# A change to a kernel

A Trainium2 kernel in Tile. Each change is traced through the code before it is run; then its result is given, and at the end why.

## The inputs

From the reference program:

~~~python
D_MODEL = 2048
BATCH = 1
SEQ = 1024
DEPTH = 1
D_MIX = D_MODEL
RWKV_W = D_MIX // 2
HGRN_W = D_MIX - RWKV_W
RWKV_HEAD = 64
RWKV_HEADS = RWKV_W // RWKV_HEAD
HGRN_EXPAND = 128
HGRN_HEADS = HGRN_W // HGRN_EXPAND
HGRN_DV = HGRN_W // HGRN_HEADS
DECAY_LORA = 96
A_LORA = 96
CHUNK = 64
NORM_EPS = 1e-6
LNX_EPS = 64e-5
N_RWKV_COLS = 4 * RWKV_W + DECAY_LORA + A_LORA
N_HGRN_COLS = 4 * HGRN_W
N_IN = N_RWKV_COLS + N_HGRN_COLS
kernel_name = "hymba_rwkv7_hgrn2_layer"
_first_inputs = setup_inputs
_narrow_inputs = setup_inputs
_drawn_inputs = setup_inputs
def setup_inputs(seed: int = 0) -> dict:
    key = jax.random.key(seed)
    ks = jax.random.split(key, 20)
    f32 = jnp.float32
    nrm = lambda k, s, sc: (jax.random.normal(k, s, f32) * sc)
    return {
        "x": nrm(ks[0], (BATCH, SEQ, D_MODEL), 1.0),
        "norm_g": 1.0 + nrm(ks[1], (DEPTH, D_MODEL), 0.02),
        "w_in": nrm(ks[2], (DEPTH, D_MODEL, N_IN), D_MODEL ** -0.5),
        "mu": jax.random.uniform(ks[3], (DEPTH, N_RWKV_COLS), f32, 0.0, 1.0),
        "w0": jax.random.uniform(ks[4], (DEPTH, RWKV_W), f32, -4.0, 0.0),
        "w2": nrm(ks[5], (DEPTH, DECAY_LORA, RWKV_W), 0.1),
        "a0": nrm(ks[6], (DEPTH, RWKV_W), 0.1),
        "a2": nrm(ks[7], (DEPTH, A_LORA, RWKV_W), 0.1),
        "k_k": 0.85 + nrm(ks[8], (DEPTH, RWKV_W), 0.02),
        "k_a": 1.0 + nrm(ks[9], (DEPTH, RWKV_W), 0.02),
        "r_k": nrm(ks[10], (DEPTH, RWKV_HEADS, RWKV_HEAD), 0.1),
        "lnx_w": 1.0 + nrm(ks[11], (DEPTH, RWKV_W), 0.02),
        "lnx_b": nrm(ks[12], (DEPTH, RWKV_W), 0.01),
        "hgrn_norm_g": 1.0 + nrm(ks[13], (DEPTH, HGRN_W), 0.02),
        "lb_param": nrm(ks[14], (DEPTH + 1, HGRN_W), 0.1),
        "w_out": nrm(ks[15], (DEPTH, D_MIX, D_MODEL), D_MIX ** -0.5),
        "final_g": 1.0 + nrm(ks[16], (D_MODEL,), 0.02),
    }
def setup_inputs(seed=0):
    import zlib
    import numpy as np
    out = dict(_first_inputs(seed))
    spreads = {}
    factors = {'a0': 4.554,
     'k_k': 8.0,
     'k_a': 8.0,
     'lnx_w': 8.0,
     'lnx_b': 8.0,
     'hgrn_norm_g': 7.459,
     'final_g': 2.899}
    for name, (base, spread) in spreads.items():
        noise = np.random.default_rng([zlib.crc32(name.encode()), seed]).standard_normal(out[name].shape)
        drawn = base * np.exp(spread * noise) if base else spread * noise
        out[name] = __import__('jax').numpy.asarray(drawn.astype(out[name].dtype))
    for name, factor in factors.items():
        out[name] = (out[name] * factor).astype(out[name].dtype)
    return out
def setup_inputs(seed=0):
    out = dict(_narrow_inputs(seed))
    wider = {'k_k': 11.39,
     'k_a': 3.76,
     'lnx_w': 5.09,
     'lnx_b': 10.34,
     'hgrn_norm_g': 4.25,
     'final_g': 3.26}
    for name, times in wider.items():
        mean = out[name].mean()
        out[name] = (mean + times * (out[name] - mean)).astype(out[name].dtype)
    return out
def setup_inputs(seed=0):
    import zlib
    import numpy as np
    out = dict(_drawn_inputs(seed))
    spreads = {}
    factors = {}
    for name, (base, spread) in spreads.items():
        noise = np.random.default_rng([zlib.crc32(name.encode()), seed]).standard_normal(out[name].shape)
        drawn = base * np.exp(spread * noise) if base else spread * noise
        out[name] = __import__('jax').numpy.asarray(drawn.astype(out[name].dtype))
    for name, factor in factors.items():
        out[name] = (out[name] * factor).astype(out[name].dtype)
    return out
~~~

## The kernel

This version passes the check below. Parts that the changes do not touch are left out, as marked.

~~~python
import math
from functools import partial
from contextlib import ExitStack
import numpy as np
import concourse.bass as bass
import concourse.tile as tile
from concourse import mybir
F32 = mybir.dt.float32
F32R = mybir.dt.float32r
U8 = mybir.dt.uint8
AF = mybir.ActivationFunctionType
ALU = mybir.AluOpType
AX = mybir.AxisListType
P = 128
T = 1024
D = 2048
W = 1024
HT = 512
NK = D // P
NP = 8
LORA = 96
C0 = math.exp(-0.5)
NORM_EPS = 1e-6
LNX_EPS = 64e-5
R0, K0, V0, G0, WD0, AD0 = 0, W, 2 * W, 3 * W, 4 * W, 4 * W + LORA
HQ0 = 4 * W + 2 * LORA
HF0, HI0, HG0 = HQ0 + W, HQ0 + 2 * W, HQ0 + 3 * W
VMU, VW0, VA0, VKK, VKA, VRK, VLW, VLB, VHN, VLP, VMWD, VMAD, NVEC = (
    0, 32, 40, 48, 56, 64, 72, 80, 88, 96, 112, 113, 114,
)
CID, CPK, CBO, CRS, CIQ, NCST = 0, 128, 384, 512, 1024, 1280
LEVELS = (1, 2, 4, 8, 16, 32)
def shape_constants():
# ... lines 34 to 47 left out
    u = np.arange(64)
    for l, b in enumerate(LEVELS):
        lo = 2 * b * (u // b)
        m[:, P + 64 * l : P + 64 * (l + 1)] = (p[:, None] >= lo) & (p[:, None] < lo + b)
    return c, m
class Layer:
    def __init__(self, ctx, tc):
        self.tc, self.nc = tc, tc.nc
        self.cp = ctx.enter_context(tc.tile_pool(name="const", bufs=1))
        self.ps = ctx.enter_context(tc.tile_pool(name="ps", bufs=1, space=bass.MemoryType.PSUM))
        self.dr = ctx.enter_context(tc.tile_pool(name="dr", bufs=1, space=bass.MemoryType.DRAM))
    def constants(self, cst, msk, vecs, ng):
        nc, cp = self.nc, self.cp
        self.cst = cp.tile([P, CIQ], F32, name="cst")
        self.csrc = cst
        self.msk = cp.tile([P, P + 64 * len(LEVELS)], U8, name="msk")
        self.vec = cp.tile([P, NVEC], F32, name="vec")
        nc.sync.dma_start(out=self.vec, in_=vecs)
        nc.sync.dma_start(out=self.cst[:, CID : CID + P], in_=cst[:, CID : CID + P])
        self.msrc = msk
        self.ident = self.cst[:, CID : CID + P]
        self.ng = cp.tile([P, NK], F32, name="ng")
        nc.sync.dma_start(out=self.ng, in_=ng)
    def derived(self):
        nc, cp, v = self.nc, self.cp, self.vec
        self.omu = cp.tile([P, 34], F32, name="omu")
        nc.vector.tensor_scalar(self.omu[:, 0:32], v[:, VMU : VMU + 32], -1.0, 1.0, op0=ALU.mult, op1=ALU.add)
        nc.vector.tensor_scalar(self.omu[:, 32:34], v[:, VMWD : VMWD + 2], -1.0, 1.0, op0=ALU.mult, op1=ALU.add)
        self.hw0 = cp.tile([P, NP], F32, name="hw0")
        self.ha0 = cp.tile([P, NP], F32, name="ha0")
        self.hka = cp.tile([P, NP], F32, name="hka")
        self.oka = cp.tile([P, NP], F32, name="oka")
        self.hhn = cp.tile([P, NP], F32, name="hhn")
# ... lines 81 to 84 left out
        mx = cp.tile([P, NP], F32, name="lbmx")
        e = cp.tile([P, 2, NP], F32, name="lbe")
# ... lines 87 to 92 left out
        lb = cp.tile([P, NP], F32, name="lb")
        nc.vector.tensor_tensor(lb, e[:, 0, :], mx, op=ALU.mult)
        self.fm = cp.tile([P, NP], F32, name="fm")
        self.fc = cp.tile([P, NP], F32, name="fc")
        nc.vector.tensor_scalar(self.fm, lb, -0.5, 0.5, op0=ALU.mult, op1=ALU.add)
        nc.vector.tensor_tensor(self.fc, lb, self.fm, op=ALU.add)
    def scan_state(self, ctx):
        nc = self.nc
        self.sp = ctx.enter_context(self.tc.tile_pool(name="scan", bufs=1))
        sp = self.sp
        mf = sp.tile([P, P + 64 * len(LEVELS)], F32, name="mf", tag="BK")
        nc.sync.dma_start(out=mf, in_=self.msrc)
        nc.gpsimd.tensor_copy(self.msk, mf)
        self.rstate = [self.dr.tile([P, 64], F32, name=f"rstate{i}") for i in range(NP)]
        self.hstate = [self.dr.tile([P, P], F32, name=f"hstate{i}") for i in range(NP)]
        self.ones = sp.tile([P, P], F32R, name="ones")
        nc.vector.tensor_copy(self.ones, self.cst[:, CBO : CBO + P])
        self.carry = sp.tile([P, 34], F32, name="carry")
        self.AT = sp.tile([P, 4, P], F32, name="AT")
        self.Ep = sp.tile([P, 8, 65], F32, name="Ep")
        self.YG = None
        self.TT = sp.tile([P, 8, P], F32, name="TT")
        self.LH = sp.tile([P, 8, 2, P], F32, name="LH")
        PX = sp.tile([P, 8, 64], F32, name="PX")
# ... lines 117 to 120 left out
    def psum(self, tag, bufs):
        return self.ps.tile([P, 512], F32, name=tag, tag=tag, bufs=bufs)
    def pg(self):
        return self.psum("g", 2)
    def pm(self):
        return self.psum("m", 3)
    def pc(self):
        return self.psum("c", 3)
    def tmp(self, name, bufs=1, n=HT, parts=P, tag=None):
        return self.sp.tile([parts, n], F32, name=name, tag=tag or name, bufs=bufs)
    def col_tile(self, name):
        return self.ap.tile([P, HT + 1], F32, name=name, tag="a", bufs=AB)
    def halves(self, name, src, tags=(None, None)):
        shape = list(src.shape)
        return tuple(self.sp.tile(shape, F32R, name=name + n, tag=t or name + n) for n, t in zip("hl", tags))
    def product(self, ps, w, x):
        pairs = [(a, b) for a, b in ((0, 0), (0, 1), (1, 0)) if a < len(w)]
        for n, (a, b) in enumerate(pairs):
            self.nc.tensor.matmul(ps, lhsT=w[a], rhs=x[b], start=n == 0, stop=n == len(pairs) - 1)
    def shifted(self, dst, ps, col, mu, half, rows=P):
        nc = self.nc
        s = self.col_tile("shift")
        if half == 0:
            nc.gpsimd.memset(s[:rows, 0:1], 0.0)
        else:
            nc.gpsimd.tensor_copy(s[:rows, 0:1], self.carry[:rows, col : col + 1])
        nc.scalar.activation(s[:rows, 1:], ps[:rows, :], AF.Copy, scale=mu[:rows])
# ... lines 148 to 151 left out
        if half == 0:
            nc.gpsimd.tensor_copy(self.carry[:rows, col : col + 1], s[:rows, HT : HT + 1])
    def rwkv_evac(self, which, i, half, ps, t):
        nc = self.nc
        mu = self.vec[:, VMU + 8 * which + i : VMU + 8 * which + i + 1]
        yield from self.shifted(t, ps, 8 * which + i, mu, half)
        if which == 3:
            yield
            th = self.tmp("th", 2)
            nc.scalar.activation(th, t, AF.Tanh, scale=0.5)
            yield
            nc.vector.scalar_tensor_tensor(t, th, 1.0, t, op0=ALU.add, op1=ALU.mult)
    def lora_evac(self, which, half, ps, t, parts):
        yield from self.shifted(t, ps, 32 + which, self.vec[:, VMWD + which : VMWD + which + 1], half, LORA)
        yield
        if which == 0:
            self.nc.scalar.activation(t, t, AF.Tanh)
        yield from self.halving(*parts, t)
    def halving(self, hi, lo, src):
        self.nc.scalar.copy(hi, src)
        yield
        self.nc.vector.tensor_tensor(lo, src, hi.bitcast(F32), op=ALU.subtract)
    def later(self, steps, lane):
        yield from range(steps)
        yield from lane
    def hgrn_evac(self, which, i, ps, t):
        nc = self.nc
        if which == 0:
            f, k = t
            th = self.tmp("th", 2)
# ... lines 182 to 186 left out
            nc.vector.tensor_scalar(k, f, -1.0, 1.0, op0=ALU.mult, op1=ALU.add)
        elif which == 1:
            nc.scalar.copy(t[:, :, :, 0:64], ps.rearrange("p (c x t) -> p c x t", c=4, x=2))
        elif which == 2:
            nc.scalar.copy(t, ps)
        else:
            th = self.tmp("th", 2)
            nc.scalar.activation(th, ps, AF.Tanh, scale=0.5)
# ... lines 195 to 197 left out
    def hgrn_scan(self, i, half, f, k, q, v, g, y):
# ... lines 199 to 212 left out
        AT = self.AT
# ... lines 214 to 233 left out
        for l in range(1, 8):
# ... lines 235 to 246 left out
            nt = self.sp.tile([P, n], F32, name=f"tot{b}")
# ... lines 248 to 253 left out
            for c in range(nch):
                for x in (0, 1) if b < 64 else (0,):
                    nc.tensor.matmul(
                        pl[hp[x], c * 64 : (c + 1) * 64],
                        lhsT=k[:, c * P + 64 * x : c * P + 64 * x + 64],
                        rhs=qp[:, cs[c]].rearrange("p (n e j) -> p n e j", e=2, j=b)[:, :, 1, :],
                        start=True,
                        stop=True,
                    )
            if b < 64:
                m = self.msk[:, P + 64 * l : P + 64 * (l + 1)]
                nc.vector.copy_predicated(
                    AT.rearrange("p c (n e j) -> p c n e j", e=2, j=b)[:, :, :, 1, :],
                    m.rearrange("p (n j) -> p n j", j=b).unsqueeze(1).broadcast_to([P, nch, 64 // b, b]),
                    pl[:, 0:256].rearrange("p (c n j) -> p c n j", c=nch, j=b),
                )
            else:
                nc.scalar.copy(AT[0:64, :, 64:P], pl[0:64, 0:256].rearrange("p (c j) -> p c j", c=nch))
            yield from range(H03)
        pk = self.pm()
        for c in range(nch):
            nc.tensor.transpose(pk[:, cs[c]], k[:, cs[c]], ident)
        kt = self.tmp("hkt", tag="hq")
        nc.scalar.copy(kt, pk)
        yield from range(H04)
        psu = self.pm()
        for c in range(nch):
            nc.tensor.matmul(psu[:, cs[c]], lhsT=kt[:, cs[c]], rhs=vt[:, cs[c]], start=True, stop=True)
        st = self.sp.tile([P, 5, P], F32, name="hst")
        states = [st[:, c, :] for c in range(5)]
        if half == 0:
            nc.gpsimd.memset(states[0], 0.0)
        else:
            nc.sync.dma_start(out=states[0], in_=self.hstate[i])
        for c in range(nch):
            nc.vector.scalar_tensor_tensor(
                states[c + 1], states[c], tot[:, c : c + 1], psu[:, cs[c]], op0=ALU.mult, op1=ALU.add
            )
        yield from range(H05)
        po = self.pm()
        for c in range(nch):
            nc.tensor.matmul(po[:, cs[c]], lhsT=AT[:, c, :], rhs=vt[:, cs[c]], start=True, stop=False)
            nc.tensor.matmul(po[:, cs[c]], lhsT=qp[:, cs[c]], rhs=states[c], start=False, stop=True)
        if half == 0:
            self.nc.sync.dma_start(out=self.hstate[i], in_=states[4])
        ss = self.tmp("hss", 1, 8)
        sq = self.tmp("th", 2)
        for c in range(nch):
            nc.scalar.activation(sq[:, cs[c]], po[:, cs[c]], AF.Square, accum_out=ss[:, c : c + 1])
        nc.gpsimd.tensor_scalar(ss[:, 0:nch], ss[:, 0:nch], 1.0 / P, NORM_EPS, op0=ALU.mult, op1=ALU.add)
        nc.gpsimd.tensor_tensor(ss[:, 4 : 4 + nch], ss[:, 0:nch], self.mhalf[:, 0:nch], op=ALU.pow)
        yield from range(H06)
        on = self.tmp("on", tag="hv")
        for c in range(nch):
            nc.scalar.activation(on[:, cs[c]], po[:, cs[c]], AF.Copy, scale=ss[:, 4 + c : 5 + c])
        yield from range(H07)
        pt = self.pm()
        for c in range(nch):
            nc.tensor.transpose(pt[:, cs[c]], on[:, cs[c]], ident)
        yt = self.tmp("yt", tag="hf")
        nc.vector.scalar_tensor_tensor(yt, pt, self.hhn[:, i : i + 1], g, op0=ALU.mult, op1=ALU.mult)
        self.nc.sync.dma_start(out=y, in_=yt)
    def rwkv_front(self, i, k, thwd, adm, wh, got):
        nc, sp, cst = self.nc, self.sp, self.cst
        one = lambda tile_, off=0: tile_[:, off + i : off + i + 1]
        ch = lambda x: x.rearrange("p (c t) -> p c t", t=64)
        hp = (slice(0, 64), slice(64, P))
        kk = self.tmp("kk", tag="kk")
        nc.scalar.activation(kk, k, AF.Copy, scale=one(self.vec, VKK))
        ksq = self.tmp("ksq")
        nc.scalar.activation(ksq, kk, AF.Square)
        yield from range(F00)
        pz = self.pm()
        self.product(pz, [w[:, 0, :] for w in wh], thwd)
        thw = self.tmp("th", 2)
        nc.scalar.activation(thw, pz, AF.Tanh, scale=0.5, bias=one(self.hw0))
        pn = self.pm()
        for j in range(4):
            nc.tensor.matmul(
                pn[:, 2 * j : 2 * j + 2], lhsT=ksq[:, P * j : P * j + P], rhs=cst[:, CBO : CBO + P : 64],
                start=True, stop=True,
            )
        yield from range(F01)
        nc.vector.tensor_scalar_add(thw, thw, 1.0)
        if self.YG is None:
            self.YG = sp.tile([P, 2, HT], F32, name="Y", tag="L")
        G = self.YG[:, 1, :]
        nc.vector.tensor_tensor_scan(G, cst[:, CRS : CRS + HT], thw, initial=0.0, op0=ALU.mult, op1=ALU.add)
        yield from range(F02)
        pz = self.pm()
        self.product(pz, [w[:, 1, :] for w in wh], adm)
        tha = self.tmp("tha", tag="ksq")
        nc.scalar.activation(tha, pz, AF.Tanh, scale=0.5, bias=one(self.ha0))
        D2 = self.tmp("D2", 2, 8)
        for h in (0, 1):
            for e in (0, 1):
                nc.vector.tensor_scalar(D2[hp[h], e:8:2], pn[hp[e], h:8:2], 1e-24, -2.0, op0=ALU.max, op1=ALU.mult)
        nc.vector.reciprocal(D2, D2)
        yield from range(F03)
        Em = self.tmp("Em")
        nc.scalar.activation(Em, G, AF.Exp, scale=0.5 * C0)
        km = self.tmp("km")
        nc.scalar.activation(km, tha, AF.Identity, scale=one(self.hka), bias=one(self.oka))
        yield from range(F04)
        nc.vector.tensor_tensor(km, km, k, op=ALU.mult)
        yield from range(F05)
        ab = k
        nc.vector.scalar_tensor_tensor(ab, tha, 1.0, kk, op0=ALU.add, op1=ALU.mult)
        yield from range(F05)
        BK = sp.tile([P, 8, P], F32, name="BK")
        for x, flip in ((ab, 0), (km, 1)):
            for h in (0, 1):
                nc.vector.tensor_tensor(BK[hp[h], :, hp[h ^ flip]], ch(x)[hp[h]], ch(Em)[hp[h]], op=ALU.mult)
                yield from range(F06)
        got["front"] = kk, km, G, D2, BK
    def rwkv_scan(self, i, half, r, v, g, got, lsc, xsc, y):
        nc, sp, ident, cst = self.nc, self.sp, self.ident, self.cst
        Ep, TT, LH = self.Ep, self.TT, self.LH
        one = lambda tile_, off=0: tile_[:, off + i : off + i + 1]
        ch = lambda x: x.rearrange("p (c t) -> p c t", t=64)
        hp = (slice(0, 64), slice(64, P))
        X = sp.tile([P, 9, P], F32, name="Xs")
        for h in (0, 1):
            if half == 0:
                nc.gpsimd.memset(X[hp[h], 0, hp[h]], 0.0)
            else:
                nc.sync.dma_start(out=X[hp[h], 0, hp[h]], in_=self.rstate[i][hp[h], :])
        for h in (0, 1):
            nc.gpsimd.memset(LH[hp[1 - h], :, 0, hp[h]], 0.0)
        while "front" not in got:
            yield
        kk, km, G, D2, BK = got.pop("front")
        nc.scalar.activation(Ep[:, :, 1:65], ch(G), AF.Exp, scale=-0.5 * C0)
        yield from range(R00)
        for h in (0, 1):
            nc.gpsimd.tensor_tensor(LH[hp[h], :, 1, hp[h]], ch(r)[hp[h]], Ep[hp[h], :, 1:65], op=ALU.mult)
        for h in (0, 1):
            nc.vector.tensor_tensor(LH[hp[h], :, 0, hp[h]], ch(kk)[hp[h]], Ep[hp[h], :, 0:64], op=ALU.mult)
            yield from range(R07)
        PA = sp.tile([P, 8, 64], F32, name="PA", tag="PA")
        PR = sp.tile([P, 8, P], F32, name="PR", tag="PR")
        yield from range(R08)
        for q in range(4):
            pp = self.pm()
            for c in (2 * q, 2 * q + 1):
                nc.tensor.matmul(
                    pp[:, (c % 2) * 256 : (c % 2 + 1) * 256], lhsT=BK[:, c, :], rhs=LH[:, c].rearrange("p x n -> p (x n)"),
                    start=True, stop=True,
                )
# ... lines 403 to 417 left out
        for b in (0, 1):
            for h in (0, 1):
                nc.sync.dma_start(
                    out=lsc[b, :, h].rearrange("c s t -> s c t"),
                    in_=PA[64 * h + 32 * b : 64 * h + 32 * b + 32, :, 32 * b : 32 * b + 32],
                )
        L = sp.tile([P, 32, 32], F32, name="L", tag="L")
        nc.sync.dma_start(
            out=L.rearrange("p s t -> p (s t)"),
            in_=lsc.rearrange("b c h s t -> (b c h) (s t)").unsqueeze(0).broadcast_to([4, 32, 1024]),
        )
        Xi = sp.tile([P, 8, 32], F32, name="X")
# ... lines 430 to 449 left out
        self.product(pb, [self.ones], rh)
        bv = self.tmp("bv", tag="PA")
        nc.vector.tensor_tensor(bv, pb, v, op=ALU.mult)
        nc.scalar.activation(bv, bv, AF.Identity, bias=one(self.vec, VLB))
        yield from range(R12)
        BKt = sp.tile([P, 8, P], F32, name="BKt")
# ... lines 456 to 465 left out
        w = sp.tile([P, 16, 32], F32, name="Xw")
# ... lines 467 to 472 left out
        for k in range(15, -1, -1):
            n = 32 - 2 * k
            w = sp.tile([P, 8, 2, 32], F32, name="Xw")
# ... lines 476 to 479 left out
            nc.vector.tensor_reduce(Xi[:, :, 2 * k : 2 * k + 2].unsqueeze(3), w[:, :, :, 0:n], axis=AX.X, op=ALU.add)
            yield from range(1 if k >= 8 else 2)
        nc.sync.dma_start(
            out=xsc.rearrange("b c h (q s) t -> q (b c h) (s t)", q=4), in_=Xi.rearrange("p s t -> p (s t)")
        )
        Xc = sp.tile([P, 8, 32], F32, name="Xc", tag="X")
        for b in (0, 1):
            nc.sync.dma_start(out=Xc[64 * b : 64 * b + 64], in_=xsc[b].rearrange("c h s t -> (h s) c t"))
        yield from range(R14)
        Xt = Xc[0:64]
        Xr = sp.tile([P, 8, 32], F32, name="Xr", tag="Xw")
# ... lines 491 to 493 left out
        for b in (0, 1):
            for h in (0, 1):
                to = 64 * h + 32 * b
                (nc.gpsimd.tensor_copy if b == h else nc.scalar.copy)(
                    TT[to : to + 32, :, to : to + 32], Xr[64 * b + 32 * h : 64 * b + 32 * h + 32]
                )
# ... lines 500 to 505 left out
        Y1 = sp.tile([P, 8, 32], F32, name="Y1", tag="X")[64:P]
# ... lines 507 to 519 left out
        self.YG = sp.tile([P, 2, HT], F32, name="Y", tag="L")
        Y = self.YG[:, 0, :].rearrange("p (j n) -> p j n", j=4)
        for c in range(8):
            j, e = c // 2, c % 2
            wc = Ep[:, c, 64:65]
            ps, py = self.pc(), self.pc()[:, 0:P]
            nc.tensor.matmul(ps[:, 0:P], lhsT=LH[:, c, 0, :], rhs=X[:, c, :], start=True, stop=True)
            nc.tensor.matmul(py, lhsT=LH[:, c, 1, :], rhs=X[:, c, :], start=True, stop=False)
            R = sp.tile([P, P], F32, name="R")
            nc.scalar.copy(R, ps[:, 0:P])
            SW = sp.tile([P, 64], F32, name="SW")
            for h in (0, 1):
                nc.gpsimd.tensor_scalar_mul(SW[hp[h], :], X[hp[h], c, hp[h]], wc[hp[h]])
            yield from range(R18)
            pu = ps[:, P : 2 * P]
            nc.tensor.matmul(pu, lhsT=TT[:, c, :], rhs=R, start=True, stop=True)
            nc.vector.tensor_scalar_mul(X[hp[0], c, hp[0]], pu[hp[0], hp[0]], D2[hp[0], c : c + 1])
            nc.scalar.activation(X[hp[1], c, hp[1]], pu[hp[1], hp[1]], AF.Copy, scale=D2[hp[1], c : c + 1])
            yield from range(R19)
            if c < 7 or half == 0:
                pq = ps[:, 2 * P : 3 * P]
                nc.tensor.matmul(pq, lhsT=BKt[:, c, :], rhs=X[:, c, :], start=True, stop=True)
                for h in (0, 1):
                    nc.vector.scalar_tensor_tensor(
                        X[hp[h], c + 1, hp[h]], pq[hp[h], hp[h]], wc[hp[h]], SW[hp[h], :], op0=ALU.mult, op1=ALU.add
                    )
            nc.tensor.matmul(py, lhsT=PR[:, c, :], rhs=X[:, c, :], start=False, stop=True)
            for h in (0, 1):
                nc.scalar.copy(Y[hp[e], j, hp[h]], py[hp[h], hp[h]])
            yield from range(R20)
        if half == 0:
            for h in (0, 1):
                nc.sync.dma_start(out=self.rstate[i][hp[h], :], in_=X[hp[h], 8, hp[h]])
        self.queue("norm", self.rwkv_norm(i, Y, bv, g, y))
    def rwkv_norm(self, i, Y, bv, g, y):
        nc, ident = self.nc, self.ident
        one = lambda tile_, off=0: tile_[:, off + i : off + i + 1]
        Yg = Y.rearrange("p j (h n) -> p (j h) n", h=2)
        st = self.sp.tile([P, 3, 8], F32, name="gn")
        nc.vector.tensor_reduce(st[:, 0, :].unsqueeze(2), Yg, axis=AX.X, op=ALU.add)
        nc.gpsimd.tensor_scalar_mul(st[:, 0, :], st[:, 0, :], 1.0 / 64)
        yield from range(N00)
        nc.vector.tensor_tensor(Yg, Yg, st[:, 0, :].unsqueeze(2).broadcast_to([P, 8, 64]), op=ALU.subtract)
        sq = self.tmp("th", 2)
        nc.scalar.activation(sq.rearrange("p (j n) -> p j n", j=4), Y, AF.Square)
        yield from range(N01)
        nc.vector.tensor_reduce(st[:, 1, :].unsqueeze(2), sq.rearrange("p (g n) -> p g n", n=64), axis=AX.X, op=ALU.add)
        nc.gpsimd.tensor_scalar(st[:, 1, :], st[:, 1, :], 1.0 / 64, LNX_EPS, op0=ALU.mult, op1=ALU.add)
        nc.gpsimd.tensor_tensor(st[:, 2, :], st[:, 1, :], self.mhalf, op=ALU.pow)
        yield from range(N02)
        nc.vector.tensor_tensor(Yg, Yg, st[:, 2, :].unsqueeze(2).broadcast_to([P, 8, 64]), op=ALU.mult)
        yield from range(N03)
        pt = self.pm()
        for j in range(4):
            nc.tensor.transpose(pt[:, j * P : (j + 1) * P], Y[:, j, :], ident)
        yt = self.tmp("yr", tag="PR")
        nc.vector.scalar_tensor_tensor(yt, pt, one(self.vec, VLW), bv, op0=ALU.mult, op1=ALU.add)
        nc.vector.scalar_tensor_tensor(yt, yt, 0.5, g, op0=ALU.mult, op1=ALU.mult)
        self.nc.sync.dma_start(out=y, in_=yt)
    def split(self, hi, lo, src, high=None, low=None):
        (high or self.nc.scalar.copy)(hi, src)
        (low or self.nc.vector).tensor_tensor(lo, src, hi.bitcast(F32), op=ALU.subtract)
    def weights(self, blocks):
        self.plan, self.part = [], 0
        self.raws, self.parts, self.lows = [], [], []
        for w, col, n in blocks:
            ks = PART // max(n, P)
            self.plan += [(w, col, n, k, ks) for k in range(0, NK, ks)]
    def load(self, upto):
        nc, wp, plan = self.nc, self.wp, self.plan
        while len(self.raws) * 2 < min(upto, len(plan)):
            w, col, n, k, ks = plan[len(self.raws) * 2]
            raw = wp.tile([P, 2 * ks, PART // ks], F32, name="raw", bufs=RAWB)
            nc.sync.dma_start(
                out=raw[:, :, 0:n],
                in_=w[k * P : (k + 2 * ks) * P, col : col + n].rearrange("(k p) c -> p k c", p=P),
            )
            self.raws.append(raw)
    def halve(self, upto, pool=False):
        nc, wp, plan = self.nc, self.wp, self.plan
        while len(self.parts) < min(upto, len(plan)):
# ... lines 601 to 604 left out
            else:
                hi = wp.tile([P, ks, PART // ks], F32R, name="whi", bufs=WB)
                lo = wp.tile([P, ks, PART // ks], F32R, name="wlo", bufs=WB)
            raw = self.raws[m // 2][:, m % 2 * ks : (m % 2 + 1) * ks, 0:n]
            nc.scalar.copy(hi[:, :, 0:n], raw)
            self.lows.append(partial(
                (nc.gpsimd if pool else nc.vector).tensor_tensor,
                lo[:, :, 0:n], raw, hi[:, :, 0:n].bitcast(F32), op=ALU.subtract,
            ))
            self.parts.append((hi, lo))
    def lower(self):
        for low in self.lows:
            low()
        self.lows = []
    def feed(self):
        self.load(self.part + DAHEAD)
        self.halve(self.part + SAHEAD)
        self.part += 1
        return self.parts[self.part - 1]
    def gemm(self, xs, evac, refill=None, last=False):
        nc = self.nc
        n = self.plan[self.part][2]
        ps = self.pg()
        for kk in range(NK):
# ... lines 629 to 637 left out
            if kk == 0:
                self.flush()
            if refill and (kk if last else kk >= NK - YL):
                next(refill)
            self.step()
# ... lines 643 to 646 left out
    def tile_product(self, ps, x, a, hi, lo, first, last):
        mm, ts = self.nc.tensor.matmul, slice(a * P, (a + 1) * P)
        mm(ps, lhsT=x[:, 0, ts], rhs=hi, start=first, stop=False)
        mm(ps, lhsT=x[:, 0, ts], rhs=lo, start=False, stop=False)
        mm(ps, lhsT=x[:, 1, ts], rhs=hi, start=False, stop=last)
    def out_gemm(self, xs, half, refill=None, last=False):
        _, col, n, _, ks = self.plan[self.part]
        self.odd = not self.odd
        ps = [t()[:, 0:n] for t in ((self.pg, self.pg, self.pc, self.pc) if self.odd else (self.pm, self.pm, self.pm, self.pc))]
        for kk in range(NK):
            if kk % ks == 0:
                hi, lo = self.feed()
            for a in range(4):
# ... lines 660 to 664 left out
                self.step()
            if refill and (kk if last else kk >= NK - YL):
                next(refill)
        if last and refill:
            next(refill)
        self.evac = lambda: self.queue("out", self.out_cols(half, col, ps))
    def out_last(self, xs, half, out):
        _, col, n, _, ks = self.plan[self.part]
# ... lines 673 to 686 left out
    def step(self):
        for lane in list(self.scans):
            todo = self.scans[lane]
            if next(todo[0], self) is self:
                todo.pop(0)
                if not todo:
                    del self.scans[lane]
    def queue(self, lane, scan):
        where = self.held if self.hold and lane == "out" else self.scans
        where.setdefault(lane, []).append(scan)
    def drain(self, lane):
        for scan in self.scans.pop(lane, []):
            for _ in scan:
                pass
    def release(self):
        for lane, todo in self.held.items():
            self.scans.setdefault(lane, []).extend(todo)
        self.held = {}
    def flush(self):
        if self.evac:
            self.evac()
        self.evac = None
    def rstd(self, ss, n, count):
        nc = self.nc
        nc.gpsimd.tensor_scalar(ss, ss, 1.0 / count, NORM_EPS, op0=ALU.mult, op1=ALU.add)
        nc.gpsimd.tensor_tensor(ss, ss, self.mhalf[:, 0:n], op=ALU.pow)
    def start(self, xp, x, constants, xs):
# ... lines 714 to 716 left out
        ss = self.cp.tile([P, 4, 2], F32, name="xss")
        rs = self.cp.tile([P, 4], F32, name="xrs")
        xr = xp.tile([P, 4, D], F32, name="xr")
        sq = xp.tile([P, 2, D // 2], F32, name="sq")
# ... lines 721 to 728 left out
        def square(a):
            xa, xb = (xr[:, a, c] for c in halves)
            nc.scalar.activation(sq[:, 0, :], xa, AF.Square, accum_out=ss[:, a, 0:1])
            nc.vector.scalar_tensor_tensor(
                sq[:, 1, :], xb, 1.0, xb, op0=ALU.mult, op1=ALU.mult, accum_out=ss[:, a, 1:2]
            )
            nc.gpsimd.tensor_tensor(rs[:, a : a + 1], ss[:, a, 0:1], ss[:, a, 1:2], op=ALU.add)
            self.rstd(rs[:, a : a + 1], 1, D)
        def scale(g, e):
            for a in (2 * g, 2 * g + 1):
                xa, r = xr[:, a, (halves[0], slice(1024, 1536), slice(1536, D))[e]], rs[:, a : a + 1]
                if e == 1:
                    nc.scalar.activation(xa, xa, AF.Copy, scale=r)
                else:
                    (nc.gpsimd if e else nc.vector).tensor_scalar_mul(xa, xa, r)
        self.mhalf = self.cp.tile([P, 8], F32, name="mhalf")
        nc.gpsimd.memset(self.mhalf, -0.5)
        z = xp.tile([P, HT], mybir.dt.bfloat16, name="z")
# ... lines 747 to 750 left out
        ps = self.pg()
# ... lines 752 to 754 left out
        for t in range(2 * NK + PREP):
            if t < 2 * NK:
# ... lines 757 to 761 left out
                if t in SQUARE:
                    square(2 + SQUARE.index(t))
                for n, u in enumerate(SCALE):
                    if t == u:
                        scale(*divmod(n, 3))
                if g == 0:
                    xs.append(self.xp.tile([P, 2, HT], F32R, name="xs", tag="xs", bufs=NK))
# ... lines 769 to 787 left out
    def prep_ahead(self, x, ng, half, dst):
        nc = self.nc
        xv = x[half * HT : (half + 1) * HT, :].rearrange("(a p) d -> p a d", p=P)
        ss = self.cp.tile([P, 4, 4], F32, name="xsa")
        for a in range(4):
            for b in range(4):
                xr = self.col_tile("xr")[:, 0:HT]
                nc.sync.dma_start(out=xr, in_=xv[:, a, b * HT : (b + 1) * HT])
                yield from range(A00)
                nc.scalar.activation(xr, xr, AF.Square, accum_out=ss[:, b, a : a + 1])
                yield from range(A01)
        rs = self.cp.tile([P, 4], F32, name="xra")
        nc.vector.tensor_reduce(rs.unsqueeze(2), ss.rearrange("p b a -> p a b"), axis=AX.X, op=ALU.add)
        self.rstd(rs, 4, D)
        for k in range(NK):
            xr = self.col_tile("xr")[:, 0:HT].rearrange("p (a d) -> p a d", a=4)
            nc.sync.dma_start(out=xr, in_=xv[:, :, k * P : (k + 1) * P])
            yield from range(A02)
            nc.vector.tensor_tensor(xr, xr, rs.unsqueeze(2).broadcast_to([P, 4, P]), op=ALU.mult)
            yield from range(A03)
# ... lines 808 to 814 left out
    def refill(self, src, xs):
        nc, wp = self.nc, self.wp
        got = []
        self.refilling = True
        for k in range(-YL, NK):
            while len(got) < min(k // 2 + YB, NK // 2):
                t = wp.tile([P, 2, HT], F32, name="raw", bufs=RAWB)
                for e in range(2):
                    nc.sync.dma_start(out=t[:, e, :], in_=src[2 * len(got) + e])
                got.append(t)
            if k >= 0:
                x = self.xp.tile([P, 2, HT], F32R, name="xs", tag="xs", bufs=NK)
                high = nc.vector.tensor_copy if k % 4 == 3 else None
                low = nc.gpsimd if k % 4 != 1 else None
                self.split(x[:, 0, :], x[:, 1, :], got[k // 2][:, k % 2, :], high, low)
                xs.append(x)
            self.refilling = k < NK - 1
            yield
    def out_evac(self, j, ps):
        ot = self.col_tile("ot")[:, 0:HT]
        self.nc.scalar.copy(ot, ps)
        self.queue("out", self.out_rows(j, ot))
    def out_rows(self, j, ot):
        nc = self.nc
# ... lines 839 to 853 left out
    def out_square(self, half, a, col, n):
        nc, (h, ss) = self.nc, self.hs[half]
        sq = self.op.tile([P, HT], F32, name="sq", bufs=2)
        j = self.nss[half][a]
        self.nss[half][a] += 1
        nc.scalar.activation(sq[:, 0:n], h[a][:, col : col + n], AF.Square, accum_out=ss[:, a, j : j + 1])
    def out_gain(self, half, a, col, n):
        hc = self.hs[half][0][a][:, col : col + n]
        self.nc.vector.tensor_tensor(hc, hc, self.fg[:, col : col + n], op=ALU.mult)
    def out_add(self, half, a, col, ps):
        hc = self.hs[half][0][a][:, col : col + ps.shape[-1]]
        self.nc.vector.tensor_tensor(hc, hc, ps, op=ALU.add)
    def out_cols(self, half, col, ps):
        n = ps[0].shape[-1]
        for a in range(4):
            self.out_add(half, a, col, ps[a])
            yield
        for a in range(4):
            self.out_square(half, a, col, n)
            yield
        for a in range(4):
            self.out_gain(half, a, col, n)
            yield
    def out_load(self, x, half):
        nc, op = self.nc, self.op
        h = [op.tile([P, D], F32, name="h", bufs=4) for _ in range(4)]
        self.hs.append((h, op.tile([P, 4, 8], F32, name="oss", bufs=2)))
        for a in range(4):
            row = half * HT + a * P
            (nc.gpsimd if half else nc.sync).dma_start(out=h[a], in_=x[row : row + P, :])
            yield
    def out_store(self, out, half, a, last):
        nc, (h, ss) = self.nc, self.hs[half]
        rs = self.op.tile([P, 1], F32, name="hrs", bufs=4)
        nc.vector.tensor_reduce(rs, ss[:, a, 0 : self.nss[half][a]], axis=AX.X, op=ALU.add)
        self.rstd(rs, 1, D)
        yield
        yield
        yield
        row = half * HT + a * P
        if last < D:
            hc = h[a][:, last:]
            nc.vector.scalar_tensor_tensor(hc, hc, rs, self.fg[:, last:], op0=ALU.mult, op1=ALU.mult)
        for e, c in ((1, slice(0, D // 2)), (0, slice(D // 2, last))):
            if e:
                nc.scalar.activation(h[a][:, c], h[a][:, c], AF.Copy, scale=rs)
            else:
                nc.vector.tensor_scalar_mul(h[a][:, c], h[a][:, c], rs)
            c = slice(c.start, c.start + D // 2)
            nc.sync.dma_start(out=out[row : row + P, c], in_=h[a][:, c])
        yield
    def out_finish(self, out, half):
        for a in range(4):
            yield from self.out_store(out, half, a, D)
OWAIT = 23
H00 = 12
H01 = 1
H02 = 3
H03 = 1
H04 = 3
H05 = 2
H06 = 3
H07 = 3
F00 = 1
F01 = 1
F02 = 2
F03 = 1
F04 = 2
F05 = 2
F06 = 2
R00 = 1
R07 = 1
R08 = 2
R09 = 2
R10 = 1
R11 = 15
R12 = 1
R13 = 0
R14 = 15
R15 = 1
R16 = 3
R17 = 4
R18 = 1
R19 = 2
R20 = 1
N00 = 3
N01 = 3
N02 = 3
N03 = 4
A00 = 13
A01 = 1
A02 = 10
A03 = 6
A04 = 1
PART = 512
LAST = 256
LASTK = PART // LAST
RAWB = 5
WB = 4
KH = 4
DAHEAD = 8
SAHEAD = 3
PREP = 5
SQUARE = (4, 6)
SCALE = (0, 5, 0, 11, 20, 14)
SPLIT = (2, 4, 8, 11)
WARM = 27
AB = 7
YB = 5
YL = 8
OPEN = 4
AHEAD = 1
def layer_kernel(tc, x, w_in, w2, a2, w_out, final_g, ng, vecs, cst, msk, out):
    nc = tc.nc
    with ExitStack() as ctx:
        ctx.enter_context(tc.manual_schedule())
        L = Layer(ctx, tc)
        L.xp = ctx.enter_context(tc.tile_pool(name="xs", bufs=1))
        L.wp = ctx.enter_context(tc.tile_pool(name="w", bufs=1))
        L.scans, L.held, L.hold, L.evac, L.hs = {}, {}, False, None, []
        L.nss = [4 * [0], 4 * [0]]
        L.refilling = False
        ysc = [[L.dr.tile([P, HT], F32, name=f"y{h}_{j}") for j in range(NK)] for h in (0, 1)]
        xsc = [L.dr.tile([P, HT], F32, name=f"x1_{k}") for k in range(NK)]
        orders = []
        for half in (0, 1):
            order = []
            for i in range(NP):
                rw = [("rwkv", o + i * P, P, w, i) for w, o in ((1, K0), (0, R0), (2, V0), (3, G0))]
                if i == 0:
                    rw[2:2] = [("lora", WD0, LORA, 0, i), ("lora", AD0, LORA, 1, i)]
                hg = [("hgrn", o + i * P, P, w, i) for w, o in enumerate((HF0, HQ0, HI0, HG0))]
                order += rw + hg
            orders.append(order)
        wide = [(w_out, c, HT) for c in range(0, D, HT)]
        L.weights(
            [(w_in, col, n) for order in orders for _, col, n, _, _ in order]
            + [(w_out, j * P, P) for j in range(OPEN)] + wide[OPEN * P // HT :]
            + wide[:-1] + [(w_out, D - HT, HT - LAST), (w_out, D - LAST, LAST)]
        )
        L.ap = ctx.enter_context(tc.tile_pool(name="cols", bufs=1))
        xs = []
        with tc.tile_pool(name="x", bufs=1) as xp:
            first = [L.start(xp, x, partial(L.constants, cst, msk, vecs, ng), xs)]
        with ExitStack() as sctx:
            L.scan_state(sctx)
            for half in (0, 1):
                nxt = []
                lora, got = {}, {}
                def rates(i, got):
                    got["wa"] = L.sp.tile([LORA, 2, P], F32, name="wa")
                    for e, w in enumerate((w2, a2)):
                        nc.sync.dma_start(out=got["wa"][:, e, :], in_=w[:, i * P : (i + 1) * P])
                def evac(ps, kind, which, i, half, lora, got):
                    if kind == "lora":
                        t = L.col_tile("lora")[0:LORA, 0:HT]
                        lora[which] = L.halves(("thwd", "adm")[which], t)
                        L.queue("evac", L.lora_evac(which, half, ps, t, lora[which]))
                    elif kind == "rwkv":
                        if which == 1:
                            if "wa" not in got:
                                rates(i, got)
                            got["wh"] = L.halves("wah", got["wa"])
                        got[which] = L.col_tile(("r_", "k_", "v_", "g_")[which])[:, 0:HT]
                        L.queue("evac", L.rwkv_evac(which, i, half, ps, got[which]))
                        if which == 1:
                            L.queue("wa", L.later(1 if i else 24, L.halving(*got["wh"], got.pop("wa"))))
                        if which == (2 if i == 0 else 0):
                            L.queue("front", L.rwkv_front(i, got[1], lora[0], lora[1], got["wh"], got))
                        if which == 3:
                            lsc = L.dr.tile([2, 8, 2, 32, 32], F32, name="lsc", bufs=2)
                            inv = L.dr.tile([2, 8, 2, 32, 32], F32, name="inv", bufs=2)
                            L.queue("rwkv", L.rwkv_scan(i, half, got[0], got[2], got[3], got, lsc, inv, ysc[half][i]))
                    else:
                        if which == 0:
                            t = L.tmp("hf"), L.tmp("hk")
                            if i < NP - 1:
                                rates(i + 1, got)
                        elif which == 1:
                            t = L.sp.tile([P, 4, 2, 96], F32, name="hq", tag="hq")
                        else:
                            t = L.tmp(("hv", "hg")[which - 2])
                        got[4 + which] = t
                        L.queue("evac", L.hgrn_evac(which, i, ps, t))
                        if which == 3:
                            args = (*got[4], got[5], got[6], got[7])
                            L.queue("hgrn", L.hgrn_scan(i, half, *args, ysc[half][NP + i]))
                order = orders[half]
                for b, (kind, _, _, which, i) in enumerate(order):
                    if half == 0 and b == 8 * AHEAD:
                        L.queue("prep", L.prep_ahead(x, L.ng, 1, xsc))
                    if b == len(order) - 2:
                        L.drain("prep")
                        refill = L.refill(xsc if half == 0 else ysc[0], nxt)
                    done = partial(evac, kind=kind, which=which, i=i, half=half, lora=lora, got=got)
                    if first:
                        L.evac = partial(done, first.pop())
                    else:
                        L.gemm(xs, done, refill if b >= len(order) - 2 else None, b == len(order) - 1)
                xs = nxt
            for j in range(OPEN):
                L.hold = True
                L.gemm(xs, partial(L.out_evac, j))
            while L.scans:
                L.step()
            L.hold = False
        L.op = ctx.enter_context(tc.tile_pool(name="op", bufs=1))
        L.fg = L.op.tile([P, D], F32, name="fg")
        L.kept = [L.op.tile([P, NK, LAST], F32R, name=n) for n in ("khi", "klo")]
        nc.sync.dma_start(out=L.fg, in_=final_g.partition_broadcast(P))
        L.queue("load", L.out_load(x, 0))
        L.drain("load")
        L.release()
        L.odd = False
        nxt = []
        refill = L.refill(ysc[1], nxt)
        groups = D // HT - OPEN * P // HT
        for j in range(groups):
            L.out_gemm(xs, 0, refill if j >= groups - 2 else None, j == groups - 1)
        L.flush()
        L.queue("out", L.out_finish(out, 0))
        L.queue("out", L.out_load(x, 1))
        for j in range(D // HT):
            L.out_gemm(nxt, 1)
        L.out_last(nxt, 1, out)
def pack(blocks):
    cols = []
    for b in blocks:
        b = np.asarray(b).reshape(-1)
        if b.size == LORA:
            b = np.concatenate([b, np.zeros(P - LORA, b.dtype)])
        cols.append(b.reshape(-1, P).T)
    return np.ascontiguousarray(np.concatenate(cols, axis=1))
def kernel(x, norm_g, w_in, mu, w0, w2, a0, a2, k_k, k_a, r_k, lnx_w, lnx_b, hgrn_norm_g, lb_param, w_out, final_g):
# ... lines 1088 to 1090 left out
    vecs = pack(
        [mu[: 4 * W], w0, a0, k_k, k_a, r_k, lnx_w, lnx_b, hgrn_norm_g, lb_param, mu[4 * W : 4 * W + LORA], mu[4 * W + LORA :]]
    )
    cst, msk = shape_constants()
    ins = {
        "x": np.asarray(x).reshape(T, D),
        "w_in": np.asarray(w_in).reshape(D, -1),
        "w2": np.asarray(w2).reshape(LORA, W),
        "a2": np.asarray(a2).reshape(LORA, W),
        "w_out": np.asarray(w_out).reshape(D, D),
        "final_g": np.asarray(final_g),
# ... lines 1102 to 1108 left out
    aps = [nc.dram_tensor(f"in_{n}", a.shape, mybir.dt.from_np(a.dtype), kind="ExternalInput").ap() for n, a in ins.items()]
    aps.append(nc.dram_tensor("out", (T, D), F32, kind="ExternalOutput").ap())
# ... lines 1111 to 1115 left out
~~~

## The check

Each version is built for the chip and then run in the instruction-level simulator with its race detector on. The run must end, and the outputs must be finite and agree with the reference within bounds. A version can fail by a data race, a semaphore race, a deadlock, NaN or inf, wrong values, a read of memory that it has not written, or a refusal by the build. The simulator fills memory that was never written with NaN and refuses most reads of bytes that still belong to an earlier tile. Tile gives a tile its slot at its first write; tiles of one tag take their slots in the order in which the code first writes them, while other ready work may be reordered; a deadlock over slots is found when the kernel is built.

## Change 1, to the kernel above

~~~diff
--- before.py
+++ after.py
@@ -289,6 +289,7 @@
             nc.vector.scalar_tensor_tensor(
                 states[c + 1], states[c], tot[:, c : c + 1], psu[:, cs[c]], op0=ALU.mult, op1=ALU.add
             )
+            yield
         yield from range(H05)
         po = self.pm()
         for c in range(nch):
@@ -366,7 +367,7 @@
                 nc.vector.tensor_tensor(BK[hp[h], :, hp[h ^ flip]], ch(x)[hp[h]], ch(Em)[hp[h]], op=ALU.mult)
                 yield from range(F06)
         got["front"] = kk, km, G, D2, BK
-    def rwkv_scan(self, i, half, r, v, g, got, lsc, xsc, y):
+    def rwkv_scan(self, i, half, r, v, got, lsc, xsc, y):
         nc, sp, ident, cst = self.nc, self.sp, self.ident, self.cst
         Ep, TT, LH = self.Ep, self.TT, self.LH
         one = lambda tile_, off=0: tile_[:, off + i : off + i + 1]
@@ -550,7 +551,7 @@
         if half == 0:
             for h in (0, 1):
                 nc.sync.dma_start(out=self.rstate[i][hp[h], :], in_=X[hp[h], 8, hp[h]])
-        self.queue("norm", self.rwkv_norm(i, Y, bv, g, y))
+        self.queue("norm", self.rwkv_norm(i, Y, bv, got[3], y))
     def rwkv_norm(self, i, Y, bv, g, y):
         nc, ident = self.nc, self.ident
         one = lambda tile_, off=0: tile_[:, off + i : off + i + 1]
@@ -911,7 +912,7 @@
 H02 = 3
 H03 = 1
 H04 = 3
-H05 = 2
+H05 = 1
 H06 = 3
 H07 = 3
 F00 = 1
@@ -923,7 +924,7 @@
 F06 = 2
 R00 = 1
 R07 = 1
-R08 = 2
+R08 = 4
 R09 = 2
 R10 = 1
 R11 = 15
@@ -940,9 +941,9 @@
 N01 = 3
 N02 = 3
 N03 = 4
-A00 = 13
+A00 = 24
 A01 = 1
-A02 = 10
+A02 = 20
 A03 = 6
 A04 = 1
 PART = 512
@@ -980,10 +981,11 @@
             order = []
             for i in range(NP):
                 rw = [("rwkv", o + i * P, P, w, i) for w, o in ((1, K0), (0, R0), (2, V0), (3, G0))]
+                hg = [("hgrn", o + i * P, P, w, i) for w, o in enumerate((HF0, HQ0, HI0, HG0))]
+                rw[3:3] = hg
                 if i == 0:
-                    rw[2:2] = [("lora", WD0, LORA, 0, i), ("lora", AD0, LORA, 1, i)]
-                hg = [("hgrn", o + i * P, P, w, i) for w, o in enumerate((HF0, HQ0, HI0, HG0))]
-                order += rw + hg
+                    rw[1:1] = [("lora", WD0, LORA, 0, i), ("lora", AD0, LORA, 1, i)]
+                order += rw
             orders.append(order)
         wide = [(w_out, c, HT) for c in range(0, D, HT)]
         L.weights(
@@ -1009,6 +1011,8 @@
                         t = L.col_tile("lora")[0:LORA, 0:HT]
                         lora[which] = L.halves(("thwd", "adm")[which], t)
                         L.queue("evac", L.lora_evac(which, half, ps, t, lora[which]))
+                        if which == 1:
+                            L.queue("front", L.later(6, L.rwkv_front(i, got[1], *lora.values(), got["wh"], got)))
                     elif kind == "rwkv":
                         if which == 1:
                             if "wa" not in got:
@@ -1018,12 +1022,12 @@
                         L.queue("evac", L.rwkv_evac(which, i, half, ps, got[which]))
                         if which == 1:
                             L.queue("wa", L.later(1 if i else 24, L.halving(*got["wh"], got.pop("wa"))))
-                        if which == (2 if i == 0 else 0):
-                            L.queue("front", L.rwkv_front(i, got[1], lora[0], lora[1], got["wh"], got))
-                        if which == 3:
+                            if i:
+                                L.queue("front", L.later(3, L.rwkv_front(i, got[1], *lora.values(), got["wh"], got)))
+                        if which == 2:
                             lsc = L.dr.tile([2, 8, 2, 32, 32], F32, name="lsc", bufs=2)
                             inv = L.dr.tile([2, 8, 2, 32, 32], F32, name="inv", bufs=2)
-                            L.queue("rwkv", L.rwkv_scan(i, half, got[0], got[2], got[3], got, lsc, inv, ysc[half][i]))
+                            L.queue("rwkv", L.rwkv_scan(i, half, got[0], got[2], got, lsc, inv, ysc[half][i]))
                     else:
                         if which == 0:
                             t = L.tmp("hf"), L.tmp("hk")
~~~

### Trace

**Step 1. Hunks in order.**
- `hgrn_scan`: a `yield` after each state update; PSUM tile `psu` (tag "m", 3 banks) stays open over more steps; tile `hst`.
- `rwkv_scan` loses `g`; `got[3]` is read at its end, when the norm is queued.
- Constants: H05 2 to 1, R08 2 to 4, A00 13 to 24, A02 10 to 20.
- Column order: for `i > 0` it is K, R, V, HF, HQ, HI, HG, G; for `i == 0` it is K, WD, AD, R, V, HF, HQ, HI, HG, G.
- `front` is queued at the AD evacuation with `later(6)`, or at K with `later(3)`. `rwkv_scan` is queued at V.

**Step 2. The block list.** `rw[3:3] = hg` gives eight entries, and `rw[1:1]` adds two for `i == 0`. The total is 66 as before, and the plan and the evacuations both iterate over `orders`. Block 0 is still K with n=128, as the pre-computed `first` entry needs. The second block is now 96 wide; the printed part of `halve` slices `0:n`, so no column beyond n is touched. Parts of `start`, `halve` and `gemm` are left out.

**Step 3. The step clock.** One `self.step()` is printed per `kk`, so a block is 16 steps, and each evacuation runs at `kk == 0` of the next block. With V(i) at time 0 for a later head: HF 16, HQ 32, HI 48, HG 64, G 80, K(i+1) 96, R(i+1) 112, V(i+1) 128. For head 0, from K at 0: WD 16, AD 32, R 48, V 64.

**Step 4. Does `got[3]` hold this head's g when read?** `got` is one dictionary per half, so too early a read would be a missing key or the previous head's tile, and too late a read the next head's. The window after the scan starts is 80 to 208. Printed yields in `rwkv_scan`: R00 1, R07 2, R08 4, R12 1, the k loop 8 + 16 = 24, R14 15, the chunk loop 8 × 4 = 32; that is 79. Alone this would be one short. The left-out lines hold the uses of R09, R10, R11, R15, R16, R17, whose values sum to 2+1+15+1+3+4 = 26, so one use of each gives 105; if R09 repeats over the four `q` trips, 111. Either falls inside 80 to 208. The G evacuation has also had about 25 steps to emit its writes of g.

**Step 5. Does the last head work?** In half 0, G(7) flushes in the first block of half 1, but the `partial` carries the old `got`. In half 1 it flushes in the first OPEN `gemm`, at time 80, and OPEN supplies 64 steps. The read near 105 to 111 follows.

**Step 6. Front, i > 0: are its inputs written first?** K flush at step 0. `later(1, halving)` emits hi at step 1 and lo at step 2. `later(3, front)` emits `kk` at step 3 and the `pz` product over `wh` at step 4. So `wh` is complete. `k` is written inside `shifted`, whose lines 148 to 151 are partly left out; the scale into `s` is at step 0, and four left-out lines stand before the carry copy. The printed lines show no delay past step 3.

**Step 7. Front, i = 0.** K flush 0 with `later(24)`: hi at 24, lo at 25. AD flush at 32, front body at 38, product over thwd at 39, over adm at 42. thwd was queued at 16, and adm at 32 needs `shifted`, one yield and the halving's yield. `lora.values()` is in insertion order, WD first, and both keys exist by then, so thwd and adm arrive in their right places. Front ends: 38+1+1+2+1+2+2+2+8 = 57, before V at 64. In half 1 `got` is new, so `rates(0)` runs again; the `wa` tile is free.

**Step 8. The shared "L" tag.** Front writes G into `self.YG[:, 1, :]`, which must already be the tile that scan(i) makes after its solve. Relative to the HG flush h0, scan(i) still starts at h0−64; `YG` is made 2 steps later through R08. Front's G was written at h0+34 and is now at h0+32+3+2 = h0+37, 3 later. With the count of step 4, YG appears at about 111−32 = 79, that is h0+15. The other edge: norm(i), about 13 yields from 111, ends near 124; L(i+1) is written after 128 plus at least 7 more yields. Y is therefore fully read in code order before its slot is wanted.

**Step 9. v and scan begin together.** The scan now starts in the step in which V's evacuation is emitted. Its first printed read of v is the `bv` product, well after R11. Left-out lines 403 onward come only after R00 + 2·R07 + R08 = 7 steps, so an evacuation of a few steps is ahead of them. r was evacuated 16 steps earlier.

**Step 10. PSUM tag "m".** `psu` is read over four steps, near the front's `pn`, which lives from its matmuls to D2 three steps later. Could four tiles be open? psu and po are one lane, sequential; pn is one, and each pz is written and read within one step. The scan is then in its chunk loop, which uses `pc`. That is at most three open tiles, matching the three banks. Relative phase moved by three steps only.

**Step 11. Tag "a", seven slots.** Around h0+48: k, g, r, one shift, one xr from prep. At h0+64: v, r, shift, xr, perhaps g. At OPEN: g with ot tiles, the first at time 96 and the second at 112. Seven covers these.

**Step 12. Other single-slot tags.** hf, hk, hq, hv: HF(i+1) flushes at h0+80 as before, and hgrn_scan grows by three steps. kk(i+1) is written at time 99, after the scan's early reads; BK(i+1) at about 109, after BKt; D2 has two slots. PR and PA move by R08 together with the norm's end. "th" with two slots: thw at h0+36, G's th at h0+18, the norm's sq after both; they do not pile up.

**Step 13. Prep.** 16×25 + 16×26 = 816 printed yields, plus left-out ones, against 56×16 = 896 from b=8 to b=64. `L.drain("prep")` completes any remainder before the refill reads `xsc`.

**Step 14. Weighing.** No printed line reaches a failure. The riskiest access is `got[3]` at scan end; the R11 and R16/R17 delays put it after G's flush at 80, and the next overwrite is at 208. What remains open is the left-out part of `shifted` against the three-step lead, and slot order under the new emission. The forecast is that the version passes.

Verdict before the run: it passes the check (chance of passing: 80 in 100).

### Result

The version passed the check. It also gave the right result on a Trainium2 chip.

## Why change 1 passed

A near version deadlocked:

~~~text
DeadlockException: Deadlock detected!
Tile PA_2115 (needed by I-2139, InstTensorTensor from kernel.py::407) is waiting for a slot of tag 'PA' (without tag= or offset=, a tile's tag is its name) of pool 'scan' (bufs=1); all of that tag's slots are held by bv_1218.
Tile m_2177 (needed by I-2178, InstMatmult from kernel.py::400) is waiting for a slot of tag 'm' (without tag= or offset=, a tile's tag is its name) of pool 'ps' (bufs=3); all of that tag's slots are held by m_2136, m_2154, m_2165.
If the tiles on a line above must be live at the same time, raise bufs= for their tag or give some of them another tag.
  line 1115, in kernel: with tile.TileContext(nc) as tc:
~~~

From that version to this one:

~~~diff
--- before.py
+++ after.py
@@ -985,5 +985,5 @@
                 rw[3:3] = hg
                 if i == 0:
-                    rw[2:2] = [("lora", WD0, LORA, 0, i), ("lora", AD0, LORA, 1, i)]
+                    rw[1:1] = [("lora", WD0, LORA, 0, i), ("lora", AD0, LORA, 1, i)]
                 order += rw
             orders.append(order)
~~~

The weakest place is the single slot of tag `PA` in pool `scan`. Head 0's `bv = self.tmp("bv", tag="PA")` holds it until `rwkv_norm` has read `bv` in `nc.vector.scalar_tensor_tensor(yt, pt, one(self.vec, VLW), bv, ...)`. Head 1's scan then writes its `PA`. Tiles of one tag take slots in written order, and under `tc.manual_schedule()` VectorE issues the `PA` write and `bv`'s last read in the order in which the code writes them, so that norm must be emitted first.

`rw[1:1]` keeps this order. K, WD, AD, R, V of head 0 flush at steps 0, 16, 32, 48, 64. The front starts at 38 after `later(6)` and ends at 57, so the scan queued at V finds `"front"` in `got` at once.

With `rw[2:2]` the order is K, R, WD, AD, V. AD flushes at 48, and the front runs from 54 to 73. The scan from 64 idles about nine steps in `while "front" not in got`, while head 1's V stays at 192. Head 0's norm slips towards head 1's scan.

The message shows the outcome: `PA_2115` waits for `bv_1218`, and three `m` tiles are stuck behind it. That these are heads 1 and 0 is likely, since only `i == 0` differs. The slot rule comes from the checker's terms and the message.

The trace in hindsight. Step 7 decided it: the front ends at 57, before V at 64, the order that the near version breaks. One figure is false: step 8's norm that "ends near 124", built on step 4's highest count of 111, is too low, because it would leave the near version about two steps to spare. Step 12 passed over the real edge with "PR and PA move by R08 together with the norm's end" and never compared `bv`'s last read with the next `PA`. Step 8 timed the same pair for tag "L": norm near 124 against 128 plus 7, a margin of 11. The near version loses about nine of these and still deadlocks, so the real margin is at most about nine, and the scan is longer than the 105 to 111 of step 4. Steps 4 and 8 counted R09 to R11 and R15 to R17 on left-out lines, where a delay may be used more than once; step 10's phase of the chunk loop, step 6's `shifted` and step 9's evacuation also rest on guesses. The pass settles the doubts on `shifted` and slot order for this version.

To carry over. When a change reorders blocks that queue interleaved generators, compute for the irregular first head when each producer ends and its consumer starts. Then compare the last read of each one-slot tile with the next head's first write under that tag.
